# A change to a kernel

A Trainium2 kernel in raw Bass. Each change is traced through the code before it is run; then its result is given, and at the end why.

## The inputs

From the reference program:

~~~python
D_MODEL = 1024
BATCH = 1
SEQ = 256
DEPTH = 2
GRID_W = 64
CTX_LEN = 256
D_MIX = 1024
HEAD_DIM = 64
EPS = 1e-6
A_GROUPS = 4
A_WIDTH = A_GROUPS * HEAD_DIM
CHUNK = 128
B_HEADS = 8
B_KV_HEADS = 2
B_GROUP = B_HEADS // B_KV_HEADS
B_WIDTH = B_HEADS * HEAD_DIM
B_KV_WIDTH = B_KV_HEADS * HEAD_DIM
Q_BLOCK = 128
ATTN_SCALE = HEAD_DIM ** -0.5
ROPE_THETA = 10000.0
HALF_ROT = HEAD_DIM // 2
ROPE_FREQS = HALF_ROT // 2
C_HEADS = 4
C_WIDTH = C_HEADS * HEAD_DIM
M_CHUNK = 128
F_BIAS_LO = 3.0
F_BIAS_HI = 6.0
SPLIT_SIZES = (A_WIDTH, A_WIDTH, A_WIDTH,
               B_WIDTH, B_KV_WIDTH, B_KV_WIDTH, B_WIDTH,
               C_WIDTH, C_WIDTH, C_WIDTH, C_WIDTH, C_WIDTH, 4 * C_HEADS)
D_IN = 3 * A_WIDTH + 2 * B_WIDTH + 2 * B_KV_WIDTH + 5 * C_WIDTH + 4 * C_HEADS
N_MIXERS = 2
N_A_LAYERS = (DEPTH + 1) // 2
N_B_LAYERS = DEPTH // 2
ATTN_SCALE_2 = HEAD_DIM ** -0.5
A_DILATED = ((128, 1), (512, 4), (2048, 16))
A_N_GROUPS = 3
B_HEADS_2 = D_MODEL // HEAD_DIM
def setup_inputs(seed=0):
    out = dict(first_inputs(seed))
    for name, value in second_inputs(seed + 1).items():
        if name != "x":
            out[name + "_2"] = value
    return out
def setup_inputs(seed=0):
    import zlib
    import numpy as np
    out = dict(_drawn_inputs(seed))
    spreads = {}
    factors = {'b_ada': 4.506,
     'g_norm': 5.502,
     'b_s': 8.0,
     'g_q': 8.0,
     'g_k': 8.0,
     'g_head': 8.0,
     'norm_mix_2': 8.0,
     'norm_ffn_2': 4.813,
     'rel_bias_2': 4.696,
     'a_q_norm_2': 8.0,
     'a_k_norm_2': 8.0,
     'b_f_bias_2': 8.0,
     'b_q_norm_2': 8.0,
     'b_k_norm_2': 8.0,
     'router_group_b_2': 7.751,
     'router_expert_b_2': 8.0}
    for name, (base, spread) in spreads.items():
        noise = np.random.default_rng([zlib.crc32(name.encode()), seed]).standard_normal(out[name].shape)
        drawn = base * np.exp(spread * noise) if base else spread * noise
        out[name] = __import__('jax').numpy.asarray(drawn.astype(out[name].dtype))
    for name, factor in factors.items():
        out[name] = (out[name] * factor).astype(out[name].dtype)
    return out
~~~

## The kernel

This version passes the check below. Parts that the changes do not touch are left out, as marked.

~~~python
from contextlib import ExitStack
import numpy as np
import concourse.bass as bass
from concourse import mybir
F32 = mybir.dt.float32
F32R = mybir.dt.float32r
ALU = mybir.AluOpType
ACT = mybir.ActivationFunctionType
AX = mybir.AxisListType
D = 1024
KB = D // 128
T = 4
LAT = (2, 3)
# ... lines 14 to 21 left out
RING = 6
# ... lines 23 to 34 left out
CTX_LAST = [(3328, 3344), (1280, 1536), None, None, (2304, 2560), (2560, 2816), None]
# ... lines 36 to 45 left out
GROUPS = ([(2, 4, 0), (2, 4, 1), (0, 2, 0), (0, 2, 1)], [(2, 4, 0), (2, 4, 1)])
# ... lines 47 to 59 left out
        for half in range(2):
# ... lines 61 to 83 left out
    for half in range(2):
# ... lines 85 to 91 left out
    for half in range(2):
# ... lines 93 to 98 left out
    for half in range(2):
# ... lines 100 to 103 left out
def build(nc, A, out):
    es = ExitStack()
    with es:
# ... lines 107 to 176 left out
        ps = es.enter_context(nc.psum_tensor("ps", [128, 4096], F32))[:, :]
        hankel = nc.dram_tensor("hankel", [2, 3, 48, HANKEL], F32).ap()
        def bank(b, lo=0, hi=512):
# ... lines 180 to 207 left out
        def S(name):
            if name not in sem:
                sem[name] = es.enter_context(nc.semaphore(name))
            return sem[name]
# ... lines 212 to 215 left out
        for name in ("const_in", "rows_in", "rows_late", "x_in", "oh_in", "chain_dve", "chain_act", "pe_freed", "dve_freed",
                     "vec_T", "vec_cols", "silu_e", "silu_done", "ada_sums", "ada_cols", "mods_done",
                     "sq_sum", "xs", "xs_T", "xt_act", "xt_dve", "proj", "evict", "a2d", "d2a", "p2d", "d2p",
                     "p2a", "a2p", "row_scores", "row_max", "row_sum", "row_log", "max_rows", "max_T", "shift_rows", "scores", "probs",
# ... lines 220 to 232 left out
            def at(self, name):
                return self.n.get(name, 0)
# ... lines 235 to 261 left out
        released, units, outs, dve_items, ada_items, mixed = [], 0, 0, 0, 0, 0
        units_at = {}
        for n, it in enumerate(flat):
# ... lines 265 to 274 left out
            if kind == "win":
                if first:
                    units += T if it[1] == 0 or CTX_LAST[CHUNKS.index(it[2:4])] else 2
# ... lines 278 to 280 left out
            elif kind in ("awin", "bwin"):
                if first:
                    units += 2
                    units_at[n] = units
# ... lines 285 to 287 left out
            elif kind == "bwf":
                units += 2
            elif kind == "wout":
                if first:
                    if it[2] == 0:
                        units += 14
# ... lines 294 to 310 left out
            released.append(("proj", units))
# ... lines 312 to 350 left out
        def _(sp):
# ... lines 352 to 380 left out
            while n < len(flat):
# ... lines 382 to 399 left out
                expert, done = group[s] * 4 + e, full[n % RING]
                if part < 2:
                    d4 = slot(n).rearrange("p (k w n) -> p k w n", k=4, w=2)
                    for w, name in enumerate(("w_gate_2", "w_up_2")):
                        src = A[name][layer, bass.ds(expert, 1), 512 * part:512 * part + 512, :]
                        sp.dma_start(d4[:, :, w, :], src.rearrange("e (k p) n -> p (e k) n", p=128)).then_inc(done, 16)
                else:
                    src = A["w_down_2"][layer, bass.ds(expert, 1)]
                    sp.dma_start(slot(n).rearrange("p (k n) -> p k n", k=2),
                                 src.rearrange("e (k p) n -> p (e k) n", p=128)).then_inc(done, 16)
                n += 1
            for t in LAT:
# ... lines 412 to 468 left out
        ident_r, causal, both = rounded[:, 0:128], [rounded[:, 128:256], rounded[:, 256:384]], rounded[:, 384:400]
# ... lines 470 to 522 left out
        def act_block2(act, c, link, norm, transposed_rows, evict, from_dve, rstd_small, exponentials, row_sums, row_logs, gate_rows_out, s_):
            def split_x(n, half):
                act.wait_ge(S("xt_act"), 4 * n + 2 * half - 2)
# ... lines 526 to 544 left out
            def qkv(item_kind, chunks, first, gain, beside=None):
# ... lines 546 to 561 left out
                act.wait_ge(S("pv"), c.at("units"))
# ... lines 563 to 587 left out
            def dilated_attention(half):
                c.up("row_max", 12)
                used = OUTPUTS_BLOCK1 + 4 * half + 4
                for u in range(12):
                    cols = 384 if u % 3 == 0 else 256
                    s_.activation(PB2[:, u % 2, :, 0:cols], exponentials(u, cols), ACT.Exp).then_inc(S("probs"), 1)
# ... lines 594 to 606 left out
            def forget_attention():
# ... lines 608 to 612 left out
                for p in range(8):
# ... lines 614 to 618 left out
                    ins.then_inc(S("probs"), 1)
                    if p > 0:
                        forget_high(p - 1, c.at("units") - 1)
                forget_high(7, c.at("units"))
            def forget_high(p, units):
                act.wait_ge(S("pv"), units)
# ... lines 625 to 632 left out
            def moe(i):
# ... lines 634 to 637 left out
                for k in range(0, KB, 2):
                    act.wait_ge(S("xs_T"), c.up("xs_T", 2) - 1)
                    s_.activation(XT[:, k, 256:512], bank(k, 256, 512), ACT.Identity, scale=A2[:, i, 1, k:k + 1]
                                  ).then_inc(S("xt_act"), 1)
# ... lines 642 to 716 left out
            transposed_rows(LAT, lambda s: A2[:, 0, 0, :], lambda s: M2[:, 0, 0:8], dst=XR)
# ... lines 718 to 724 left out
            norm(LAT, lambda s: A2[:, 1, 0, :], lambda s: M2[:, 1, 0:8], dst=XR)
            act.wait_ge(S("pv"), c.at("units"))
# ... lines 727 to 736 left out
        def dve_block2(dve, c, invert_rstd, link, to, tt, ts, from_act, from_pe, ada_ops, ada_cols, pending, mods, norm, row_max, split_max, columns_of, out_proj, v):
# ... lines 738 to 1094 left out
            norm(LAT, lambda s: A2[:, 0, 0, :], lambda s: M2[:, 0, 0:8], dst=XR)
# ... lines 1096 to 1100 left out
            out_proj(LAT, lambda t: 0, first_inverted)
            moe(0)
            norm(LAT, lambda s: A2[:, 1, 0, :], lambda s: M2[:, 1, 0:8], dst=XR)
# ... lines 1104 to 1121 left out
            out_proj(LAT, lambda t: 0, first_inverted)
            moe(1)
        def pe_block2(pe, c, mm, tp, keep_warm, ada, norm_by_tile, unit, project, from_dve, head, max_rows_transposed, row_bank, gate_rows, out_proj, gate_sets):
# ... lines 1125 to 1165 left out
                    before = chunks[n][0]
                pe.wait_ge(S("evict"), c.at("proj"))
                pe.wait_ge(S("a2p"), c.at("a2p"))
            def out_part(kind, g_col, pairs_ready):
                us = [(c.up("outp") - 1, t, n) for t in LAT for n in range(2)]
                lows = "wo_lo" if kind == "bwout" else "wo_lo_dve"
                def products(u, t, n, ks):
                    at = slice(128 * (t - 2), 128 * (t - 1))
                    for k in ks:
                        _, _, hi, lo = out_block(kind, 2 * k + n)
                        ins = passes(bank((u + 2) % 4), lambda s: YP[:, s, k, at], lambda s: (hi, lo)[s], k == 0, k == 7)
                    return ins
                pairs_ready(4)
                pe.wait_ge(S(lows), 8)
                for u, t, n in us:
                    ins = products(u, t, n, range(4))
                ins.then_inc(S("out_first"), 1)
                if g_col is not None:
                    pe.wait_ge(S("o_used"), c.at("o_used"))
                    gate_rows([g_col])
                pairs_ready(8)
                pe.wait_ge(S(lows), 16)
                for u, t, n in us:
                    products(u, t, n, range(4, 8)).then_inc(S("outp"), 1)
            def moe(i):
                complete = c.up("x_tile", 2)
                def transposes(t, blocks):
                    for k in blocks:
                        ins = tp(bank(k, 128 * t, 128 * t + 128), X[:, t, 128 * k:128 * k + 128])
                        if t == 3:
                            ins.then_inc(S("xs_T"), 1)
# ... lines 1197 to 1205 stand in the diff
                for r in range(2):
                    for j in range(4):
                        at = 20 * (KB * i + 4 * r + j)
                        ins = mm(bank(0, 0, 256)[32 * j:32 * j + 32, :], RWf[:, at:at + 32], XT[:, 4 * r + j, 256:512],
                                 start=(r == 0), stop=(r == 1))
                ins.then_inc(S("logits_T"), 1)
                mm(bank(2, 0, 128), ones, tri[0], start=True, stop=True)
                if i == 0:
                    ada(1, bank(6, 256, 264))
                else:
                    keep_warm(1, 6)
                pe.wait_ge(S("logits_sb"), i + 1)
                for t in range(2):
                    ins = mm(bank(1, 32 * t, 32 * t + 20), R[:, R_LOGITS + 128 * t:R_LOGITS + 128 * t + 128],
# ... lines 1220 to 1225 stand in the diff
                    for n, (a, t) in enumerate(terms):
                        ins = mm(o, a, hot[t], start=(n == 0), stop=(n + 1 == len(terms)))
                ins.then_inc(S("p2d"), 1)
                gate_rows([M2[:, i, 40:48]])
# ... lines 1230 to 1237 stand in the diff
                    if k == 4:
                        pe.wait_ge(S("gate_rows_sb"), 3 + 2 * i + 2)
                    for t in range(2):
                        for n, part in enumerate((XSH, XSL)):
                            ins = mm(bank(k, 0, 256).rearrange("p (n j) -> p n j", n=2), part[:, t, 128 * k:128 * k + 128],
                                     PM_r[:, :, t, :], start=(t == 0 and n == 0), stop=(t == 1 and n == 1))
                    ins.then_inc(S("px"), 1)
                pe.wait_ge(S("px_act"), 4 * i + 2)
                for n in range(2):
                    for t in range(2):
                        ins = tp(bank(2, 256 * n + 128 * t, 256 * n + 128 * t + 128), PM[:, n, t, :])
                ins.then_inc(S("perm_T"), 1)
                keep_warm(3, 0)
                def sorted_gates():
                    from_dve()
                    pe.wait_ge(S("px_dve"), 4 * i + 4)
                    for n in range(2):
                        for t in range(2):
                            ins = mm(bank(7, 16 * n, 16 * n + 16), PM[:, n, t, :],
                                     R[:, R_G16 + 16 * t:R_G16 + 16 * t + 16], start=(t == 0), stop=(t == 1))
                    ins.then_inc(S("p2d"), 1)
                def buffer(x, part):
                    return WP[:, (MOE_ITEMS.index((x, part)) + 1) % CONV]
                def ready(x, part, half):
                    pe.wait_ge(S("w_lo"), 96 * i + 2 * MOE_ITEMS.index((x, part)) + half + 1)
                def first_gate_up():
                    w = WP[:, 1].rearrange("p s (k n) -> p s k n", k=4)
                    pe.wait_ge(S("x_lo"), 2 * i + 1)
                    for k in range(4):
                        if k % 2:
                            pe.wait_ge(S("w_lo"), 96 * i + k // 2 + 1)
# ... lines 1269 to 1344 left out
                if i == 0:
                    keep_warm(2, 7)
# ... lines 1347 to 1363 left out
            def dilated_attention(half):
# ... lines 1365 to 1414 left out
                def values_of(u):
                    p, g = u // 3, u % 3
                    pe.wait_ge(S("probs"), probs0 + u + 1)
                    if g == 0 and p >= 2:
                        pe.wait_ge(S("o_used"), used0 + p - 1)
                    o, sums = bank(4 + p % 2, 0, 256), bank(4 + p % 2, 256, 512)
                    for kb in range(2):
                        for to in (o, sums):
                            for i in range(2):
                                at = 64 * (2 * p + i)
                                weights = DV[:, kb, g, at:at + 64] if to is o else ones[:, 0:64]
                                if g == 0:
                                    lo, hi = ((0, 256), (256, 384))[kb]
                                    ins = mm(to[head(i), 128 * kb:256], weights, PB2[:, u % 2, i, lo:hi],
                                             start=(kb == 0 and to is o), stop=False)
                                else:
                                    ins = mm(even_odd(to[head(i), :])[:, kb], weights, PB2[:, u % 2, i, 128 * kb:128 * kb + 128],
                                             start=False, stop=(g == 2 and kb == 1 and to is sums))
                    ins.then_inc(S("pv"), 1)
                probs0 = c.up("probs", 12) - 12
                used0 = c.up("o_used", 4) - 4
                pe.wait_ge(S("rounded"), 2)
                def maxima_transposed(p, at):
                    pe.wait_ge(S("max_rows"), c.up("max_rows"))
                    for n, o in ((0, lambda t: bank(at, 128 * t, 128 * t + 128)[0:33, :]),
                                 (3, lambda t: even_odd(bank(at, 256, 512)[0:33, :])[:, t])):
                        for t in range(2):
                            col = 2 * n + t
                            ins = tp(o(t), DM[p % 2][:, col:col + 33])
                    ins.then_inc(S("max_T"), 1)
                for u in range(4):
                    rows_of(u)
                maxima_transposed(0, 4)
# ... lines 1448 to 1457 stand in the diff
                            pe.wait_ge(S("o_used"), used0 + p)
                        maxima_transposed(p + 1, 5 - p % 2)
                    if u > 0:
                        values_of(u - 1)
                    if u + 4 < 12:
                        rows_of(u + 4)
                values_of(11)
                if half == 0:
                    for n in range(3):
                        ada(1, bank(6, 8 * n, 8 * n + 8))
            def forget_attention():
                def rows_of(p):
                    def bias(b):
                        for i in range(2):
                            hot = both[:, 2 * p + i:2 * p + i + 1].to_broadcast([128, 128])
                            mm(bank(b + i, 0, 384), hot, NCUM, start=False, stop=False)
                            for lo in (0, 256):
                                ins = mm(bank(b + i, lo, lo + 128), ident_r, causal[0], start=False, stop=(lo == 256))
                        return ins
                    row_scores(FQT, FKT, p, p, 8, bias, True)
                def scores_of(p):
                    def bias(b):
                        for i in range(2):
                            for lo in (0, 256):
# ... lines 1482 to 1487 stand in the diff
                    if p >= 2:
                        pe.wait_ge(S("o_used"), used0 + p - 1)
                    o = bank(4 + p % 2)
                    for kb, (lo, hi) in enumerate(((0, 256), (256, 384))):
                        for i in range(2):
                            at = 128 * (2 * (p % 4) + i) + 64
                            ins = mm(o[head(i), 128 * kb:256], FV[:, kb, p // 4, at:at + 64], PB2[:, p % 2, i, lo:hi],
                                     start=(kb == 0), stop=(kb == 1))
                    ins.then_inc(S("pv"), 1)
                probs0 = c.up("probs", 8) - 8
                used0 = c.up("o_used", 8) - 8
                pe.wait_ge(S("rounded"), 5)
                for p in range(8):
                    rows_of(p)
                sums0 = c.at("row_sum") - 8
                for p in range(2):
                    pe.wait_ge(S("row_sum"), sums0 + p + 5)
                    scores_of(p)
# ... lines 1506 to 1513 stand in the diff
                        scores_of(p)
                    pe.wait_ge(S("shift_rows"), c.up("shift_rows"))
                    shifted_scores(p, p)
                    if p > 0:
                        values_of(p - 1)
                values_of(7)
            assert c.at("o_used") == OUTPUTS_BLOCK1, c.at("o_used")
            pe.wait_ge(S("mods_done"), 3)
            norm_by_tile(LAT, before_sum=3, before_last=12, before_chunks=3)
            for half in range(2):
                qkv("awin", dilated_chunks(half), 9 * half, 1, True)
# ... lines 1525 to 1531 stand in the diff
                    item_ready(pe, n)
                    w = slot(n)[:, 0:KB * 16].rearrange("p (k n) -> p k n", k=KB)
# ... lines 1534 to 1539 stand in the diff
                pe.wait_ge(S("lf"), 1)
                for lo in (0, 128):
                    mm(bank(6, lo, lo + 128)[0:16, :], LF[:, 0:16], tri[0], start=True, stop=True)
                mm(bank(6, 256, 384)[0:16, :], LF[:, 0:16], ones, start=True, stop=False)
                mm(bank(6, 256, 384)[0:16, :], LF[:, 16:32], tri[0], start=False, stop=True)
                mm(bank(6, 384, 400), tri[0], LF[:, 0:16], start=True, stop=True)
                mm(bank(6, 400, 416), ones, LF[:, 0:16], start=True, stop=False)
                mm(bank(6, 400, 416), tri[0], LF[:, 16:32], start=False, stop=True).then_inc(S("cums"), 1)
            qkv("bwin", forget_chunks(), 18, 2, beside={1: sums_of_log_sigmoid})
            pe.wait_ge(S("cums_sb"), 1)
            forget_attention()
            out_part("bwout", None, lambda n: pe.wait_ge(S("o_used"), c.at("o_used") - 8 + n))
            moe(1)
        def bc(ap, *shape):
            return ap.unsqueeze(len(ap.shape)).to_broadcast(list(ap.shape) + [shape[0]])
        def rows(ap, n):
            return ap.unsqueeze(1).to_broadcast([ap.shape[0], n] + list(ap.shape[1:]))
        XS = Pf[:, 0:T * D].rearrange("p (t d) -> p t d", t=T)
        KD = PTf[:, 0:1024].rearrange("p (t a n) -> p t a n", t=T, a=2)
        ZM = XT
        def tile_of(j, d):
            return j if d == 0 else (1, 0, 3, 2)[j]
        def mlstm_units(l):
            return [(j, d) for j in range(4) for d in range(2) if j >= 2 or l == 0]
        def from_states(l, n):
            return 6 * l + sum(j > 0 for j, _ in mlstm_units(l)[:n + 1])
        VWS = [VW] + [GRf[:, 520 * n:520 * n + 520].rearrange("p (d h n) -> p d h n", d=2, h=4) for n in range(2)]
        STATES = [None] + [z.rearrange("p (d a n) -> p d a n", d=2, a=2)
                           for z in (ST, VWf[:, 0:260], VWf[:, 260:520])]
        def products_of_keys(j):
            return bank(4 + j, 0, 260).rearrange("p (d a n) -> p d a n", d=2, a=2) if j < 2 else \
                ps[:, 2048:3072].rearrange("p (d c) -> p d c", d=2)[:, :, 260:390].rearrange("p d (a n) -> p d a n", a=2)
# ... lines 1572 to 1623 left out
        def _(act):
# ... lines 1625 to 1676 left out
            def twice_normalized_rows():
                roots_ready()
                for t in LAT:
# ... lines 1680 to 1699 left out
            def transposed_block(k, tiles, scale, shift, dst=None):
# ... lines 1701 to 1705 left out
                ins.then_inc(S("xt_act"), 1)
            def first_layer_rows(scale, shift):
                def high(k):
                    act.wait_ge(S("xt_act" if k % 2 == 0 else "xt_dve"), k // 2 + 1)
# ... lines 1710 to 1742 left out
            def exponentials(u, cols):
                n = c.up("units") - 1
# ... lines 1745 to 1759 left out
            def attention_block1(l, logs):
                steps = row_steps(l)
                units = sum(blocks for _, blocks, _ in GROUPS[l])
                each = -(-len(logs) // units)
# ... lines 1764 to 1773 left out
                for u in range(units):
                    s_.activation(PB[u % 2].rearrange("p (i n) -> p i n", i=2), exponentials(u, 512), ACT.Exp
                                  ).then_inc(S("probs"), 1)
# ... lines 1777 to 1783 left out
            def block1(l):
                L = list(range(T)) if l == 0 else list(LAT)
# ... lines 1786 to 1843 left out
        def _(dve):
# ... lines 1845 to 2060 left out
            def attention_block1(l, gate_exponents):
                groups, chunks, steps = GROUPS[l], MODS_DURING[l], row_steps(l)
                ops = (op for ch in chunks for op in ada_ops("ada2", 0, ch))
                done, u = 0, 0
# ... lines 2065 to 2092 left out
                for g, (_, blocks, _) in enumerate(groups):
                    for kb in range(blocks):
# ... lines 2095 to 2097 left out
                        if u == 4 and len(steps) > 8:
                            columns_of("ada2", 0, chunks[0], bank(5, 0, 8))
                            done = 1
# ... lines 2101 to 2115 left out
                for ch in chunks[done:]:
# ... lines 2117 to 2136 left out
            def twice_inverted(t):
                y = XS[:, t - 2, :]
                if t == LAT[0]:
# ... lines 2140 to 2148 left out
            def block1(l):
# ... lines 2150 to 2170 left out
                L = list(range(T)) if l == 0 else list(LAT)
# ... lines 2172 to 2175 left out
                for k, (lo, hi) in enumerate(CHUNKS):
                    for kind, layer, ch in MODS_BEHIND[l].get(k, ()) if l == 1 else ():
                        ada(kind, layer, ch)
                    units = 4 if (l == 0 or CTX_LAST[k]) else 2
# ... lines 2180 to 2185 left out
                    dve.wait_ge(S("evict"), c.up("evict", units))
# ... lines 2187 to 2299 left out
            def mlstm(l):
                units = mlstm_units(l)
                def weighted(n):
                    j, d = units[n]
# ... lines 2304 to 2306 left out
                def scaled_state(n):
                    j, d = units[n]
# ... lines 2309 to 2315 left out
                def normalized(n):
                    j, d = units[n]
# ... lines 2318 to 2333 left out
                for n in range(len(units) + 2):
                    if n < len(units):
                        weighted(n)
                    if 1 <= n <= len(units):
# ... lines 2338 to 2361 left out
        def _(pe):
# ... lines 2363 to 2373 left out
            def keep_warm(n, b, cols=512, at=0):
                for _ in range(n):
                    mm(bank(b, at, at + cols), ones, K[:, 0:cols], start=True, stop=True)
# ... lines 2377 to 2406 left out
            def norm(tiles, blocks=range(KB)):
# ... lines 2408 to 2413 left out
                if k == KB - 1:
                    c.up("xt_act", 4)
                    c.up("xt_dve", 4)
                    pe.wait_ge(S("xt_act"), 2)
                    pe.wait_ge(S("xt_dve"), 2)
            def norm_by_tile(tiles, before_sum=0, before_last=0, before_chunks=0):
                complete = c.up("x_tile", len(tiles))
                last = 128 * tiles[-1]
                def warm_blocks(blocks):
                    for k in blocks:
                        keep_warm(1, k, 128, last)
                def transposes(t, blocks):
                    for k in blocks:
                        ins = tp(bank(k, 128 * t, 128 * t + 128), XS[:, t, 128 * k:128 * k + 128])
                        if t == tiles[-1]:
                            ins.then_inc(S("xs_T"), 1)
                for t in tiles[:-1]:
                    pe.wait_ge(S("xs"), c.up("xs"))
                    transposes(t, range(4, KB))
                warm_blocks(4 + k % 4 for k in range(before_sum))
                pe.wait_ge(S("x_tile"), complete)
                for t in tiles[:-1]:
                    transposes(t, range(4))
                warm_blocks(k % KB for k in range(before_last))
                pe.wait_ge(S("xs"), c.up("xs"))
                transposes(tiles[-1], range(KB))
                if before_chunks:
                    pe.wait_ge(S("xt_act"), c.at("xt_act") + 1)
                    keep_warm(before_chunks, 0)
                pe.wait_ge(S("xt_act"), c.up("xt_act", 4))
                pe.wait_ge(S("xt_dve"), c.up("xt_dve", 4))
# ... lines 2445 to 2493 left out
                elif n >= 4 and sums:
                    pe.wait_ge(S("row_sum"), summed if n >= ahead else summed - 3)
                elif n >= 4:
                    pe.wait_ge(S("row_max"), total)
                return row_banks(n, ahead)
            def attention_block1(l):
                groups, chunks = GROUPS[l], MODS_DURING[l]
                units = [(g, kb) for g, (_, blocks, _) in enumerate(groups) for kb in range(blocks)]
                steps = row_steps(l)
                def step(n):
                    g, t, a = steps[n]
                    t0, blocks, kv = groups[g]
                    b = row_bank(n, 8, True)
                    for t in (0, 1) if t is None else (t,):
                        for i in range(2):
                            o = bank(b + i) if blocks == 4 else bank(b + i, 256 * t, 256 * t + 256)
                            ins = mm(o, QT[head(i), 2 * kv + a, 128 * (t0 + t):128 * (t0 + t) + 128],
                                     KT[head(i), kv, 0:128 * blocks], start=True, stop=True)
                    ins.then_inc(S("row_scores"), 1)
                def unshifted_scores(u):
                    g, kb = units[u]
                    t0, _, kv = groups[g]
                    for i in range(2):
                        mm(bank(2 * (u % 2) + i), KT[head(i), kv, 128 * kb:128 * kb + 128],
                           QT[head(i), 2 * kv:2 * kv + 2, 128 * t0:128 * t0 + 256].rearrange("p a (t q) -> p t a q", t=2),
                           start=True, stop=False)
                def shifted_scores(u):
                    g, _ = units[u]
                    for i in range(2):
                        ins = mm(bank(2 * (u % 2) + i), ones_r[head(i), :], SHIFT1[g % 2][head(i), :], start=False, stop=True)
                    ins.then_inc(S("scores"), 1)
# ... lines 2525 to 2530 stand in the diff
                    for i in range(2):
                        ins = mm(bank(4)[head(i), :], P[:, kb, BV + 64 * kv:BV + 64 * kv + 64], PB[u % 2][:, 512 * i:512 * i + 512],
                                 start=(kb == 0), stop=(kb == blocks - 1))
                    ins.then_inc(S("pv"), 1)
                pe.wait_ge(S("rounded"), 1)
                probs0 = c.up("probs", len(units)) - len(units)
                for n in range(8):
                    step(n)
                sums0 = c.at("row_sum") - 8
                for u in range(2):
# ... lines 2541 to 2548 stand in the diff
                        unshifted_scores(u)
                    if kb == 0:
                        pe.wait_ge(S("shift_rows"), c.up("shift_rows"))
                    shifted_scores(u)
                    if 8 + u < len(steps):
                        step(8 + u)
                    if u == 4 and len(steps) > 8:
                        ada(1, bank(5, 0, 8))
                    if u == 6 and len(steps) > 8:
                        max_rows_transposed(5)
                    if u > 0:
                        values(u - 1)
                values(len(units) - 1)
                keep_warm(1, 0)
                pe.wait_ge(S("o_used"), c.up("o_used"))
                for _ in chunks[1 if len(steps) > 8 else 0:]:
                    ada(1)
            def gate_rows(cols):
                for s, col in enumerate(cols):
                    for k in range(KB):
                        ins = tp(ps[:, 2048 + 1024 * s + 128 * k:2048 + 1024 * s + 128 * k + 128],
                                 col[:, k:k + 1].to_broadcast([128, 128]))
                    ins.then_inc(S("gate_rows"), 1)
            def out_proj(kind, l, tiles, lhs, last_blocks=None):
                pe.wait_ge(S("evict"), c.at("proj"))
                for t in tiles:
                    for n in range(2):
                        its = [index[(kind, l, n * 512, n * 512 + 512, h)] for h in range(2)]
                        u = c.up("outp") - 1
                        if u - outp0[0] >= 4:
                            pe.wait_ge(S("outp_used"), u - 3)
                        b = bank((u + 2) % 4)
                        if last_blocks and u == outp0[0]:
                            project(b, t, its, 0, 512, 512, lhs=lhs, blocks=range(6))
                            last_blocks()
                            pe.wait_ge(S("evict"), c.at("proj"))
                            ins = project(b, t, its, 0, 512, 512, lhs=lhs, blocks=range(6, 8))
                        else:
                            ins = project(b, t, its, 0, 512, 512, lhs=lhs)
                        ins.then_inc(S("outp"), 1)
                outp0[0] = c.at("outp")
            def out_proj_split(last_blocks):
                def block(t, q, b):
                    k = q % 8
                    _, _, hi, lo = wout_block(q)
                    y_hi, y_lo = (y[:, 128 * t:128 * t + 128] for y in y_parts(k))
                    mm(b, y_hi, hi, start=(k == 0), stop=False)
# ... lines 2596 to 2601 stand in the diff
                    for t in range(T):
                        ins = block(t, q, bank(4 + t))
                        if q == 7:
                            ins.then_inc(S("outp"), 1)
                    if q < 7:
                        ins.then_inc(S("wout_used"), 1)
                    if q == 4:
                        last_blocks()
                for q in range(8, 12):
                    pe.wait_ge(S("wout_lo"), q + 1)
                    for t in range(T):
                        ins = block(t, q, bank(t))
                    ins.then_inc(S("wout_used"), 1)
                for t in range(T):
                    for q in range(12, 16):
                        pe.wait_ge(S("wout_lo"), q + 1)
                        ins = block(t, q, bank(t))
                    ins.then_inc(S("outp"), 1)
                c.up("outp", 8)
                outp0[0] = c.at("outp")
            outp0, gate_sets = [0], [0]
            def mlstm(l):
                units, done = mlstm_units(l), 8 * l
                def tile_and_rows(n):
                    j, d = units[n]
                    t = tile_of(j, d)
                    return slice(128 * t, 128 * t + 128), t, 4 * d + j, d, j
                def queries_by_keys(n):
                    cols, _, _, _, _ = tile_and_rows(n)
                    if n >= 2 and units[n - 2][0] > 0:
                        pe.wait_ge(S("inter"), from_states(l, n - 2))
                    for h in range(4):
                        at = 64 * (h - h % 2)
                        ins = mm(bank(2 * (n % 2) + h % 2, at, at + 128), MQT[head(h % 2), h // 2, cols],
                                 MKT[head(h % 2), h // 2, cols], start=True, stop=True)
                    ins.then_inc(S("qk"), 1)
                def transposed(n):
                    cols, _, q, d, j = tile_and_rows(n)
                    pe.wait_ge(S("z"), done + n + 1)
                    if n == 0:
                        pe.wait_ge(S("states"), l + 1)
                    for h in range(4):
                        ins = tp(bank(4 + n % 2, 128 * h, 128 * h + 128), ZM[:, q, 128 * h:128 * h + 128])
                    ins.then_inc(S("z_T"), 1)
                    if j == 0:
                        return
                    for h in range(4):
                        at = 65 * (h // 2)
                        ins = mm(bank(2 * (n % 2) + h % 2, at, at + 65), MQT[head(h % 2), h // 2, cols],
                                 STATES[j][head(h % 2), d, h // 2, :], start=True, stop=True)
                    ins.then_inc(S("from_state"), 1)
                def numerators(n):
                    _, t, _, _, _ = tile_and_rows(n)
                    pe.wait_ge(S("z_T_sb"), done + n + 1)
                    if n >= 2:
                        pe.wait_ge(S("num_used"), done + n - 1)
                    for h in range(4):
                        ins = mm(bank(6 + n % 2, 65 * h, 65 * h + 65), E[:, n % 2, 128 * h:128 * h + 128],
                                 VX[:, t, h, :], start=True, stop=True)
                    ins.then_inc(S("num"), 1)
                pe.wait_ge(S("vw"), 6 * l + 6)
                for j in range(3):
                    for d in range(2):
                        for h in range(4):
                            ins = mm(products_of_keys(j)[head(h % 2), d, h // 2, :],
                                     P[:, tile_of(j, d), CK + 64 * h:CK + 64 * h + 64], VWS[j][:, d, h, :],
                                     start=True, stop=True)
                ins.then_inc(S("kv"), 1)
# ... lines 2670 to 2677 stand in the diff
                        numerators(n - 2)
                if l == 0:
                    keep_warm(1, 4)
            def block1(l):
                L = list(range(T)) if l == 0 else list(LAT)
                n = len(L)
                pe.wait_ge(S("mods_done"), l + 1)
                if l == 0:
                    norm(range(T), range(6, KB))
                else:
                    norm_by_tile(range(T), before_last=5, before_chunks=3)
                def sums_and_groups():
                    from_dve()
                    for d in range(2):
                        mm(bank(4, 16 * d, 16 * d + 16), tri[d], LF[:, 16 * d:16 * d + 16], start=True, stop=True)
                    mm(bank(4, 32, 64), ones, LF, start=True, stop=True).then_inc(S("p2d"), 1)
                    for g in range(4):
                        ins = tp(bank(5, 128 * g, 128 * g + 128), WS[:, l, g, :])
                    ins.then_inc(S("p2d"), 1)
                def columns_and_mixed_values():
                    from_dve(2)
                    tp(bank(4, 64, 192)[0:32, :], Z).then_inc(S("p2d"), 1)
                    for g in range(4):
                        ins = mm(ps[:, 2560 + 64 * n * g:2560 + 64 * n * (g + 1)].rearrange("p (t d) -> p t d", t=n),
                                 Ef[:, 128 * g:128 * g + 128], P[:, L[0]:L[0] + n, AV + 64 * g:AV + 64 * g + 64],
                                 start=True, stop=True)
                    ins.then_inc(S("p2d"), 1)
                def largest():
                    from_dve()
                    tp(bank(4, 192, 224), zmax.to_broadcast([32, 128])).then_inc(S("p2d"), 1)
                behind = (sums_and_groups, columns_and_mixed_values, largest)
# ... lines 2709 to 2742 left out
                    next_z_row()
                    unit(lambda b: [tp(b[:, 128 * t:128 * t + 128], P[:, t, BQ + 128 * a:BQ + 128 * a + 128]) for t in L][-1])
                for a in range(2):
                    next_z_row()
                    unit(lambda b: [tp(b[:, 128 * t:128 * t + 128],
                                       KD[:, t, a, :]) for t in range(T)][-1])
                for col in (CQ, CK):
                    for a in range(2):
                        next_z_row()
                        unit(lambda b: [tp(b[:, 128 * t:128 * t + 128], P[:, t, col + 128 * a:col + 128 * a + 128]) for t in L][-1])
                assert not z_rows
                if l == 0:
                    pe.wait_ge(S("evict"), c.at("proj"))
                    keep_warm(1, 0)
                from_dve(2)
                pe.wait_ge(S("evict"), c.at("proj"))
                attention_block1(l)
                mlstm(l)
                gate_sets[0] = 2 if l == 0 else 1
                pe.wait_ge(S("inter"), from_states(l, len(mlstm_units(l)) - 1))
                for k in range(4):
                    for t in L:
                        ins = tp(bank(k, 128 * (t - L[0]), 128 * (t - L[0]) + 128), P[:, t, BZ + 128 * k:BZ + 128 * k + 128])
                ins.then_inc(S("p2d"), 1)
                pe.wait_ge(S("num_used"), 8 * l + len(mlstm_units(l)))
                gate_rows([M1[:, l, s, 16:24] for s in range(gate_sets[0])])
                def y_blocks(kbs):
                    if l == 0 and kbs[0] == 0:
                        pe.wait_ge(S("y_gated"), 4)
                    else:
                        from_dve()
# ... lines 2774 to 2780 stand in the diff
                    return
                out_proj("wout", l, L, lambda kb, t: P[:, t, BQ + 128 * (kb - 2):BQ + 128 * (kb - 1)] if 2 <= kb < 6
                         else XT[:, kb, 128 * t:128 * t + 128], lambda: y_blocks((6, 7)))
            pe.wait_ge(S("silu_done"), 1)
            ada_rows(0, 0)
            ada_rows(0, 1)
            pe.wait_ge(S("oh_in"), 16)
            pe.wait_ge(S("rel_in"), 16)
            pe.wait_ge(S("chain_pool"), 1)
            for g in range(3):
                mm(bank(g, 0, HANKEL)[0:48, :], RELB[0:33, :], Pf[0:33, 5000 + g * HANKEL:5000 + (g + 1) * HANKEL],
                   start=True, stop=True).then_inc(S("hk_ps"), 1)
            ada_row_cols([(0, 0)])
            for ch in (2, 3):
                ada_rows(0, ch)
                ada_row_cols([(0, ch - 1)])
            pe.wait_ge(S("hk_sb"), 1)
            norm(range(T), range(3))
            ada_row_cols([(0, 3)])
            norm(range(T), range(3, 6))
            block1(0)
            block1(1)
            pe_block2(pe, c, mm, tp, keep_warm, ada, norm_by_tile, unit, project, from_dve, head, max_rows_transposed, row_bank, gate_rows, out_proj, gate_sets)
def constants():
    k = np.zeros((128, NK), np.float32)
    i = np.arange(128)
    k[:, K_ID:K_ID + 128] = np.eye(128)
    k[:, K_J:K_J + 128] = np.eye(128)[::-1]
    k[:, K_U:K_U + 128] = i[:, None] <= i[None, :]
    k[:, K_L:K_L + 128] = i[:, None] >= i[None, :]
    k[:, K_MU:K_MU + 128] = np.where(i[None, :] > i[:, None], NEG, 0)
# ... lines 2812 to 2816 left out
        for half, at in ((0, s // 64), (1, s % 64)):
# ... lines 2818 to 2862 left out
~~~

## The check

Each version is built for the chip and then run in the instruction-level simulator with its race detector on. The run must end, and the outputs must be finite and agree with the reference within bounds. A version can fail by a data race, a semaphore race, a deadlock, NaN or inf, wrong values, a read of memory that it has not written, or a refusal by the build. The simulator fills memory that was never written with NaN and refuses most reads of bytes that still belong to an earlier tile. The race detector takes semaphore waits and drains, with what follows from them, as order. Queue order serves between TensorE's matmuls and transposes, except in the row-tile case below; on another engine it does not order a compute instruction's write after an earlier compute instruction's read, whatever the distance. It also counts as data races, when nothing orders them, two engines on one PSUM bank and 32-partition quadrant, reads included; two matmuls from different row tiles of one tiling mode into one bank and quadrant; and two Pool instructions in which different Q7 cores both read or both write the same 16 partitions, the cores being counted from each operand's start partition. A wait on an engine's compute instruction covers its earlier compute instructions. Most reads of SBUF or PSUM bytes last written under another tensor's name are refused, padding included.

## Change 1, to the kernel above

~~~diff
--- before.py
+++ after.py
@@ -1197,9 +1197,12 @@
                 pe.wait_ge(S("x_tile"), complete - 1)
                 transposes(2, range(4, KB))
                 mm(bank(7, 64, 84), ones, C_E[i], start=True, stop=True)
+                keep_warm(2, 4, 256)
                 pe.wait_ge(S("x_tile"), complete)
                 transposes(2, range(4))
                 transposes(3, range(KB))
+                pe.wait_ge(S("xt_act"), c.at("xt_act") + 1)
+                keep_warm(1, 0, 256)
                 pe.wait_ge(S("xt_act"), c.up("xt_act", 4))
                 pe.wait_ge(S("xt_dve"), c.up("xt_dve", 4))
                 first = index[("moe", i, 0, 0)]
@@ -1220,6 +1223,8 @@
                              K[:, K_SUM:K_SUM + 20], start=True, stop=True)
                 ins.then_inc(S("p2d"), 1)
                 hot = [R[:, R_HOT + 4 * t:R_HOT + 4 * t + 4] for t in range(2)]
+                keep_warm(1, 4)
+                keep_warm(1, 4, 384)
                 from_dve()
                 for o, terms in ((bank(3, 0, 4), ((ones, 0), (ones, 1))), (bank(3, 4, 8), ((tri[0], 0),)),
                                  (bank(3, 8, 12), ((ones, 0), (tri[0], 1)))):
@@ -1230,8 +1235,9 @@
                 if i == 0:
                     for n in range(1, 3):
                         ada(1, bank(6, 256 + 8 * n, 264 + 8 * n))
+                        keep_warm(1, 0)
                 else:
-                    keep_warm(2, 6)
+                    keep_warm(6, 6)
                 from_dve()
                 pe.wait_ge(S("xs_lo"), 2 * i + 2)
                 for k in range(KB):
@@ -1448,10 +1454,12 @@
                 ada(1, bank(5, 0, 8))
                 for u in range(12):
                     p, g = u // 3, u % 3
+                    if u >= 2:
+                        pe.wait_ge(S("probs"), probs0 + u - 1)
+                    if half == 1 and u == 9:
+                        keep_warm(2, 2 * (u % 2))
                     if g == 0:
                         pe.wait_ge(S("shift_rows"), c.up("shift_rows"))
-                    if u >= 2:
-                        pe.wait_ge(S("probs"), probs0 + u - 1)
                     scores_of(u)
                     if g == 2 and p < 3:
                         if p > 0:
@@ -1482,6 +1490,8 @@
                                 mm(bank(b + i, lo, lo + 128), ident_r, causal[1], start=False, stop=False)
                     unshifted_scores(FQT, FKT, p, p, bias)
                 def values_of(p):
+                    if p == 0:
+                        keep_warm(1, 7)
                     pe.wait_ge(S("probs"), probs0 + p + 1)
                     if p == 0:
                         pe.wait_ge(S("gate_rows_sb"), 6)
@@ -1506,8 +1516,10 @@
                 pe.wait_ge(S("row_sum"), sums0 + 7)
                 gate_rows([M2[:, 1, 16:24]])
                 pe.wait_ge(S("row_sum"), sums0 + 8)
-                keep_warm(2, 7)
+                keep_warm(5, 7)
+                keep_warm(1, 7, 384)
                 max_rows_transposed(6)
+                keep_warm(1, 7)
                 for p in range(8):
                     if p >= 2:
                         pe.wait_ge(S("probs"), probs0 + p - 1)
@@ -1525,7 +1537,7 @@
                 dilated_attention(half)
             out_part("awout", M2[:, 0, 16:24], lambda n: pe.wait_ge(S("o_lo"), n))
             moe(0)
-            norm_by_tile(LAT, before_sum=6, before_last=4)
+            norm_by_tile(LAT, before_sum=6, before_last=4, before_chunks=1)
             n = index[("bwf", 0)]
             for t in LAT:
                 def gates_of(b):
@@ -1534,6 +1546,8 @@
                     for k in range(KB):
                         ins = mm(b[:, 0:16], XR[:, k, 128 * (t - 2):128 * (t - 1)], w[:, k, :],
                                  start=(k == 0), stop=(k == KB - 1))
+                        if k % 4 == 1:
+                            keep_warm(1, 7, 256)
                     return ins
                 unit(gates_of)
             def sums_of_log_sigmoid():
@@ -2525,6 +2539,8 @@
                 def values(u):
                     g, kb = units[u]
                     _, blocks, kv = groups[g]
+                    if u == 0:
+                        keep_warm(3 if l == 0 else 1, 4)
                     pe.wait_ge(S("probs"), probs0 + u + 1)
                     if kb == 0 and g > 0:
                         pe.wait_ge(S("o_used"), c.up("o_used"))
@@ -2541,8 +2557,10 @@
                     pe.wait_ge(S("row_sum"), sums0 + u + 5)
                     unshifted_scores(u)
                 pe.wait_ge(S("row_sum"), sums0 + 7)
-                keep_warm(2, 4)
+                keep_warm(3, 4)
+                keep_warm(1, 4, 384)
                 max_rows_transposed(5)
+                keep_warm(1, 4)
                 for u, (g, kb) in enumerate(units):
                     if u >= 2:
                         pe.wait_ge(S("probs"), probs0 + u - 1)
@@ -2596,6 +2614,7 @@
                     mm(b, y_hi, lo, start=False, stop=False)
                     return mm(b, y_lo, hi, start=False, stop=(k == 7))
                 pe.wait_ge(S("gate_rows_sb"), 2)
+                keep_warm(2, 4)
                 for q in range(8):
                     pe.wait_ge(S("wout_lo"), q + 1)
                     pe.wait_ge(S("yo_lo"), q + 1)
@@ -2670,8 +2689,14 @@
                 for n in range(len(units) + 2):
                     if n == 1:
                         keep_warm(1, 2)
+                    if 2 <= n < len(units):
+                        keep_warm(1, 4 + (n - 1) % 2, 128 if n < 5 and l == 0 else 256)
                     if n < len(units):
                         queries_by_keys(n)
+                    if n == 1:
+                        keep_warm(2 - l, 4)
+                    if n == len(units):
+                        keep_warm(1, 4 + (n - 1) % 2, 512 if l == 0 else 256)
                     if 1 <= n <= len(units):
                         transposed(n - 1)
                     if n >= 2:
@@ -2774,7 +2799,7 @@
                     for kb in kbs:
                         unit(lambda b: [tp(b[:, 128 * t:128 * t + 128], P[:, t, YB[kb]:YB[kb] + 128]) for t in L][-1])
                 if l == 1:
-                    keep_warm(3, 7)
+                    keep_warm(5, 7)
                 y_blocks((0, 1))
                 if l == 0:
                     out_proj_split(lambda: y_blocks((6, 7)))
~~~

### Trace

1. Hunks in order.
- moe, line 1197: `keep_warm(2, 4, 256)` before `x_tile`; a wait on `xt_act` + 1, then `keep_warm(1, 0, 256)`. Banks 4 and 0, columns 0:256.
- moe, line 1220: two warm matmuls into bank 4 before `from_dve()`.
- moe, line 1230: `keep_warm(1, 0)` after each `ada`; for i == 1, six instead of two on bank 6.
- dilated attention, 1448: the `probs` wait moves ahead of `shift_rows`; two warm matmuls at half 1, u = 9.
- forget `values_of`, 1482: one warm matmul, bank 7, at p = 0.
- forget, 1506: more warm matmuls on bank 7 around `max_rows_transposed(6)`.
- 1525: `before_chunks=1` in `norm_by_tile`.
- 1534: `keep_warm(1, 7, 256)` inside `gates_of` after k = 1 and k = 5.
- block 1 `values`, 2525: three or one warm matmuls on bank 4 at u = 0.
- 2541: warm matmuls on bank 4 around `max_rows_transposed(5)`.
- `out_proj_split`, 2596: `keep_warm(2, 4)`.
- mlstm, 2670: warm matmuls on banks 4 and 5, at 2 <= n < len(units), at n == 1 and at n == len(units).
- 2774: five instead of three on bank 7.

Each one is `mm(bank(b, at, at + cols), ones, K[:, 0:cols], start=True, stop=True)`. It overwrites the named columns and, by the Trainium skill's PSUM page, clears has_written over the whole bank. The page gives no arbitration against a reader on another engine.

2. moe, first hunk. `transposes(2, range(4, KB))` puts tile 2 in columns 256:384 of banks 4 to 7. The warm matmuls in bank 4 write 0:256, so the transposed data stays, since only bits are cleared. The printed ACT readers start after `xs_T`, which only `t == 3` increments, and no such transpose has issued. Could the second one, in bank 0, meet the ACT read of `bank(0, 256, 512)`? ACT reads k = 0, 2, 4, 6 in that order with one `xt_act` each, so at + 1 means k = 0 is read. The wait `pe.wait_ge(S("xt_act"), c.at("xt_act") + 1)` closes it, and the following `c.up("xt_act", 4)` still counts from the same base.

3. moe, lines 1220 and 1230. Bank 4 was last read as XT source k = 4, which the full `xt_act` and `xt_dve` waits cover. Its next contents are the `gate_rows`, issued later on the PE queue, and matmul writes land in issue order. Bank 0 held `logits_T`; `pe.wait_ge(S("logits_sb"), i + 1)` has passed. The gate rows occupy banks 4 and 5, so bank 0 is clear of them. Bank 6 for i == 1 gets only more copies of a write already there.

4. Dilated attention. The two waits are both still made before `scores_of(u)`; the order of two waits changes nothing unless one producer depends on PE work in between, and there is none except at u = 9. There bank 2 is written after `probs` >= probs0 + 8, so units 0 to 7 are exponentiated, and unit 7 was the last in the odd pair of banks, if the pairs alternate as `2 * (u % 2)` suggests. `scores_of(9)` then starts afresh. The `scores_of` body is left out.

5. Forget attention and `gates_of`. Bank 7 was already a warm target after `row_sum` reached sums0 + 8. The later one at p = 0 follows `shifted_scores` of unit 1; outputs use banks 4 and 5 and scores the low four. `gates_of` writes bank 7 while `unit` supplies b; the bank rotation in `unit` is left out, so that place stays undecided.

6. Block 1 attention. `values(0)` runs at u = 1, before any pv product is in `bank(4)`, and its first matmul there has start=True. The warm write precedes it on the PE queue. `max_rows_transposed(5)` takes bank 5 by its argument. The row bank function is left out, but bank 4 was warmed there before after `row_sum` sums0 + 7. No fault is shown.

7. `out_proj_split`. `gate_rows_sb` >= 2 means both gate sets, in banks 4 to 7, have been read. The next writer of bank 4 is block(0, 0, bank(4)), start=True. It closes on that wait.

8. mlstm, general trips. For l = 0 there are 8 units. At n = 2 the target is bank 4 + 1 = 5, 128 columns. Bank 5 held `products_of_keys(1)` and part of j = 2. By then `transposed(0)` at n = 1 has waited `states` >= 1. At n = 5 the target is bank 4, last written by `transposed(2)`; `numerators(2)`, in trip n = 4, waited `z_T_sb` >= done + 3. That covers the reader of that transposition. At n = 8 the target is bank 5, from `transposed(5)`; `numerators(5)` in trip 7 waited for done + 6. Those close.

9. mlstm, n == 1. What does bank 4 hold when `keep_warm(2 - l, 4)` issues? Before the loop, for j in 0, 1, 2 the PE writes `products_of_keys(j)`: j = 0 is `bank(4, 0, 260)`, j = 1 is bank 5 0:260, j = 2 is columns 260:390 of banks 4 and 5. Then `ins.then_inc(S("kv"), 1)`. These are results another engine must take to form the states.

PE sequence after that, l = 0:
- n = 0: `queries_by_keys(0)`, banks 0 and 1, no wait since `n >= 2` is false.
- n = 1: `keep_warm(1, 2)`, bank 2; `queries_by_keys(1)`, banks 2 and 3, no wait.
- then two warm matmuls, bank 4, columns 0:512.
- then `transposed(0)`: `pe.wait_ge(S("z"), done + 1)` and `pe.wait_ge(S("states"), l + 1)`.

Does any wait between `kv` and the warm write cover the reads of the products? None. The last one earlier is `vw` >= 6 l + 6, which precedes the products themselves. The `states` wait, the only one after `kv` that speaks of the states, comes afterwards. The reader cannot have read before `kv`, and PE never waits for it before overwriting columns 0:512, which contain 0:260 and 260:390.

10. Could the readers be ordered otherwise? They run on VectorE or ScalarE, since GpSimd and DMA cannot reach PSUM. Their code is left out, but `STATES` in `ST` and `VWf` must come from these PSUM products, and a different engine shares no queue with the PE. For l = 1, `2 - l` is 1, so the same write remains in the second layer. The write and the reads touch the same bytes and the same bank and quadrants with no order. If the matmul won, the states would hold column sums of K instead.

11. The last hunk only adds two more copies on bank 7 in front of `y_blocks`, where three already stood, in the same place and after the same `gate_rows` call.

12. Ranking. The certain fault is step 9: an unordered write over the key products in bank 4, in `mlstm(0)`, which runs early in the kernel. It needs no particular schedule for a race detector that takes only waits and drains, with what follows from them, as order. The possible one in `gates_of` comes later. Wrong values would be the consequence, but the detector should speak first, so a data race between the warm matmul and the state reads is the forecast.

Verdict before the run: it fails with a data race (chance of passing: 4 in 100).

### Result

The version failed with a data race.

~~~text
PsumBankConflict: PSUM bank conflict (core 0): DVE READ(ps) and the earlier PE WRITE(ps) both use PSUM bank 4, partitions 0-31, and nothing orders them: the earlier instruction is PE instruction #1101 and engine DVE is only synchronized with PE instructions through #1091.
Prior Instruction I-8670 :  PE Matmult out=[dt.float32@ps_set+2048:[[4096, 128], [1, 512]]] in=[dt.float32@K_set:[[1230, 128], [1, 512]], dt.float32@K_set+768:[[1230, 128], [1, 128]]] start_tensor_calc=True stop_tensor_calc=True tile_size=(128, 128) tile_position=(0, 0) 
Current Instruction I-4277 : DVE TensorCopy wait:S[kv]>=1 out=[dt.float32@ST_set:[[260, 128], [1, 260]]] in=[dt.float32@ps_set+2048:[[4096, 128], [1, 260]]]  update:S[chain_dve]++1
~~~

## Trying a fix

Step 9 found this fault. PE #1101 is the 512-column warm matmul from `keep_warm(2 - l, 4)`. The DVE TensorCopy into ST, released by `kv` >= 1, reads bank 4 columns 0:260 and is synchronized with PE only through #1091.

~~~diff
--- before.py
+++ after.py
@@ -2689,11 +2689,9 @@
                 for n in range(len(units) + 2):
                     if n == 1:
-                        keep_warm(1, 2)
+                        keep_warm(3 - l, 2)
                     if 2 <= n < len(units):
                         keep_warm(1, 4 + (n - 1) % 2, 128 if n < 5 and l == 0 else 256)
                     if n < len(units):
                         queries_by_keys(n)
-                    if n == 1:
-                        keep_warm(2 - l, 4)
                     if n == len(units):
                         keep_warm(1, 4 + (n - 1) % 2, 512 if l == 0 else 256)
~~~

The warm matmuls of trip 1 join the one already in bank 2, before `queries_by_keys(1)` overwrites their scratch, so bank 4 stays untouched until `transposed(0)` has waited for `states`. Their number is unchanged and no wait is added. Later mlstm warm writes follow `states` or `z_T_sb`. The remaining risk is a fault hidden by the first, chiefly bank 7 in `gates_of`, though `unit` likely uses only the low four banks. Chance of passing: 88 in 100.

The patched version passed the check.

The run confirms that nothing left unordered in bank 4 remains for the detector; the patched version was not run on a chip. It cures the fault: bank 4 is no longer a filler target in trip 1, and the count of warm matmuls and all waits stay. It gives up their place between `queries_by_keys(1)` and the `states` wait. The forecast's words on `unit` guess at left-out lines, and no run tested the other hunks alone.

## Why change 1 failed

The rule, in the Trainium skill's PSUM page: two engines on one bank and quadrant need an order between them, and the hardware does not arbitrate. Before the change the first PE write to bank 4 after the key products was in `transposed(0)`, behind `pe.wait_ge(S("states"), l + 1)`. That version passed the check, so the reads were ordered before that write. That `states` is what orders them is read from its name and place, because its increments are left out.

A chip could be harmed, depending on timing: the PSUM page gives `PSUM_COLLISION`, status 1004 and wrong data for overlapping accesses, and a warm matmul that finishes first replaces the products (not run).

The trace in hindsight. Step 9 decided it: it lists PE's instructions after `kv`, finds no wait before the bank 4 write, and names the late `states` wait. The run showed it for the first layer; that PE makes the same unguarded write in the second, as step 10 says, follows from the printed lines, while the reader there is left out.

Step 10 left the reader open between VectorE and ScalarE because its code is left out; the message names DVE. Step 4 rested partly on the unprinted body of `scores_of`. Step 5 left the bank 7 writes in `gates_of` undecided; the patched version keeps them, so the checker accepts them, which proves nothing for the chip. The readers of the key products in step 8's bank 5 case are likewise unprinted.

To carry over. When a filler matmul is added to a PSUM bank, find the accesses that other engines make to the same bank and quadrants, and check that waits, direct or through other semaphores, order each of them before or after the filler. A wait that PE makes after the filler, even in the same trip, does not hold the filler back.
